# A change to a kernel

A Trainium2 kernel in Tile. Each change is traced through the code before it is run; then its result is given, and at the end why.

## The inputs

From the reference program:

~~~python
D_MODEL = 1024
BATCH = 1
SEQ = 1024
DEPTH = 1
F32 = jnp.float32
GRID_W = 64
CTX_LEN = 256
CHUNK = 64
EPS = 1e-6
MASK_LOG = -1e4
F_FLOOR = 1e-6
HG_HEADS = 4
HG_DK = 128
HG_DV = 128
HG_FDIM = HG_HEADS * HG_DK
HG_WIDTH = HG_HEADS * HG_DV
GLA_HEADS = 4
GLA_DK = 64
GLA_DV = 128
GLA_KEY = GLA_HEADS * GLA_DK
GLA_WIDTH = GLA_HEADS * GLA_DV
GLA_LOWRANK = 16
GLA_NORMALIZER = 16.0
GDN_HEADS = 8
GDN_DK = 128
GDN_DV = 128
GDN_KEY = GDN_HEADS * GDN_DK
GDN_WIDTH = GDN_HEADS * GDN_DV
CONV_K = 3
D_MIX = HG_WIDTH + GLA_WIDTH + GDN_WIDTH
IN_LAYOUT = (
    ("hg_q", HG_FDIM), ("hg_f", 2 * HG_FDIM), ("hg_i", HG_WIDTH), ("hg_gate", HG_WIDTH),
    ("gla_q", GLA_KEY), ("gla_k", GLA_KEY), ("gla_v", GLA_WIDTH), ("gla_gk", 2 * GLA_LOWRANK),
    ("gla_gate", GLA_WIDTH),
    ("gdn_qkv", 2 * GDN_KEY + GDN_WIDTH), ("gdn_a", 2 * GDN_HEADS), ("gdn_b", 2 * GDN_HEADS),
    ("gdn_gate", GDN_WIDTH),
)
IN_SIZES = tuple(size for _, size in IN_LAYOUT)
def setup_inputs(seed: int = 0) -> dict:
    key = jax.random.key(seed)
    ks = jax.random.split(key, 17)
    nrm = lambda k, shape, s: s * jax.random.normal(k, shape, F32)
    dt = jnp.exp(jax.random.uniform(ks[15], (DEPTH, 2, GDN_HEADS), F32,
                                    math.log(1e-3), math.log(1e-1)))
    return {
        "x": nrm(ks[0], (BATCH, SEQ, D_MODEL), 1.0),
        "c": nrm(ks[1], (BATCH, D_MODEL), 1.0),
        "ctx": nrm(ks[2], (BATCH, CTX_LEN, D_MODEL), 1.0),
        "c_ctx": nrm(ks[3], (D_MODEL,), 1.0),
        "w_ada": nrm(ks[4], (DEPTH, D_MODEL, 3 * D_MODEL), 0.5 * D_MODEL ** -0.5),
        "b_ada": nrm(ks[5], (DEPTH, 3 * D_MODEL), 0.02),
        "norm_pre": 1.0 + nrm(ks[6], (DEPTH, D_MODEL), 0.02),
        "norm_post": 1.0 + nrm(ks[7], (DEPTH, D_MODEL), 0.02),
        "w_in": nrm(ks[8], (DEPTH, D_MODEL, N_IN), D_MODEL ** -0.5),
        "hg_lb_logits": nrm(ks[9], (DEPTH, 2, HG_FDIM), 0.5),
        "gla_w_gk2": nrm(ks[10], (DEPTH, 2, GLA_LOWRANK, GLA_KEY), GLA_LOWRANK ** -0.5),
        "gla_b_gk2": nrm(ks[11], (DEPTH, 2, GLA_KEY), 0.1),
        "gdn_conv_w": nrm(ks[12], (DEPTH, CONV_K, 2 * GDN_KEY + GDN_WIDTH), CONV_K ** -0.5),
        "gdn_a_log": jnp.log(jax.random.uniform(ks[13], (DEPTH, 2, GDN_HEADS), F32, 1.0, 16.0)),
        "gdn_dt_bias": jnp.log(jnp.expm1(dt)),
        "out_norm_w": 1.0 + nrm(ks[14], (DEPTH, D_MIX), 0.02),
        "w_out": nrm(ks[16], (DEPTH, D_MIX, D_MODEL), D_MIX ** -0.5),
    }
def setup_inputs(seed=0):
    import zlib
    import numpy as np
    out = dict(_drawn_inputs(seed))
    spreads = {}
    factors = {'ctx': 4.004,
     'c_ctx': 6.455,
     'norm_pre': 6.141,
     'norm_post': 8.0,
     'gla_b_gk2': 8.0,
     'out_norm_w': 8.0}
    for name, (base, spread) in spreads.items():
        noise = np.random.default_rng([zlib.crc32(name.encode()), seed]).standard_normal(out[name].shape)
        drawn = base * np.exp(spread * noise) if base else spread * noise
        out[name] = __import__('jax').numpy.asarray(drawn.astype(out[name].dtype))
    for name, factor in factors.items():
        out[name] = (out[name] * factor).astype(out[name].dtype)
    return out
~~~

## The kernel

This version passes the check below. Parts that the changes do not touch are left out, as marked.

~~~python
from contextlib import ExitStack
import concourse.bass as bass
import concourse.tile as tile
from concourse import mybir
from concourse._compat import with_exitstack
F32 = mybir.dt.float32
F32R = mybir.dt.float32r
BF16 = mybir.dt.bfloat16
U8 = mybir.dt.uint8
AF = mybir.ActivationFunctionType
ALU = mybir.AluOpType
AX = mybir.AxisListType
PSUM = bass.MemoryType.PSUM
DRAM = bass.MemoryType.DRAM
EPS = 1e-6
F_FLOOR = 1e-6
D = 1024
KB = 8
NL = 1024
NC = 256
NT = NL + NC
CL = NL // 128
CT = NT // 128
SEGS = ((0, 512), (512, 512), (1024, 256))
LSEGS = ((0, 512), (512, 512))
O_HQ, O_HF, O_HI, O_HG = 0, 512, 1536, 2048
O_GQ, O_GK, O_GV, O_GLR, O_GG = 2560, 2816, 3072, 3584, 3616
O_DQ, O_DK, O_DV, O_DA, O_DG = 4128, 5152, 6176, 7200, 7232
ORDER = ([8, 9] + list(range(8)), [9, 8] + list(range(7, -1, -1)))
def ap(base, off, dims):
    return bass.AP(base.tensor, base.offset + off, [list(base.ap[0])] + [list(d) for d in dims])
@with_exitstack
def trunk_kernel(ctx: ExitStack, tc: tile.TileContext, x, c, ctxt, c_ctx, w_ada, b_ada, norm_pre,
# ... lines 34 to 37 left out
    def dump(name, t):
        if name in dbg:
            nc.sync.dma_start(out=dbg[name], in_=t)
    V, S, G, T = nc.vector, nc.scalar, nc.gpsimd, nc.tensor
    def pool(es, name, bufs=1, side="right", space=None):
        kw = dict(name=name, bufs=bufs)
        if space is None:
            kw.update(side=side, reuse_waits="tile")
        else:
            kw.update(space=space)
        return es.enter_context(tc.tile_pool(**kw))
    hps, gps = ExitStack(), ExitStack()
    hp = pool(hps, "hp", side="left")
    wp = pool(hps, "wp", 4, side="left")
# ... lines 52 to 55 left out
    po = pool(ctx, "po", 2, space=PSUM)
    dram = pool(ctx, "dram", 2, space=DRAM)
    dramu = pool(ctx, "dramu", 1, space=DRAM)
    def bank(shape, dt=F32):
        return mm.tile(shape, dt, tag="mm", name="mmt")
    kf = cst.tile([128, 2 * 128], F32, name="kf")
    nc.sync.dma_start(out=kf, in_=k_f32[:, 0:256])
    ident, ones = kf[:, 0:128], kf[:, 128:256]
    lmask = cst.tile([128, 7, 128], U8, name="lmask")
    sel = cst.tile([48, 16], BF16, name="sel")
    idb = cst.tile([128, 128], BF16, name="idb")
    V.tensor_copy(idb, ident)
    zb = cst.tile([1, 1], BF16, name="zb")
    V.memset(zb, 0.0)
    dmask = cst.tile([128, 3, 128], BF16, name="dmask")
    u_dram = dramu.tile([16, 128, NL], F32, name="u_dram")
    lr_dram = dramu.tile([32, NT], F32, name="lr_dram")
    hT = hp.tile([128, KB, NT], F32R, name="hT")
    hL = hp.tile([128, KB, NT], BF16, name="hL")
    pc = cst.tile([128, 140], F32, name="pc")
    modA = cst.tile([128, KB, 2], F32, name="modA")
    modB = cst.tile([128, KB, 2], F32, name="modB")
    cond = cst.tile([128, KB, 2], F32, name="cond")
# ... lines 79 to 85 left out
    onwh = cst.tile([128, 16], F32, name="onwh")
    lbA = cst.tile([128, 8], F32, name="lbA")
    lbB = cst.tile([128, 8], F32, name="lbB")
    ssall = cst.tile([128, 16, CL], F32, name="ssall")
    rqall = cst.tile([128, 8, CL], F32, name="rqall")
    def rsqrt(pl, dst, src, n, tag):
        s = pl.tile([128, n], F32, tag=tag + "s", name=tag + "s")
        S.activation(s, src, AF.Sqrt)
        V.reciprocal(dst, s)
        V.tensor_tensor(s, dst, dst, op=ALU.mult)
        V.tensor_tensor(s, s, src, op=ALU.mult)
        V.tensor_scalar(s, s, -0.5, 1.5, op0=ALU.mult, op1=ALU.add)
        V.tensor_tensor(dst, dst, s, op=ALU.mult)
    def load_w(cols, n, nk=KB):
        parts = []
        hk = 512 // n if n >= 128 else 4
        for j in range(KB // hk):
            whi = wp.tile([128, hk, n], F32R, tag="whi", name="whi")
            wlo = wp.tile([128, hk, n], F32R, tag="wlo", name="wlo")
            whb = wp.tile([128, hk, n], BF16, tag="whb", name="whb")
            wr = wp.tile([128, hk, n], F32, tag="wr", name="wr", bufs=2)
# ... lines 107 to 116 left out
    def proj_cm(w, n, t0, nt):
        ps = pj.tile([n, nt], F32, tag="pj", name="pjt")
        for k in range(KB):
            T.matmul(ps, w[k][0], hT[:, k, t0:t0 + nt], start=(k == 0), stop=False)
            T.matmul(ps, w[k][2], hL[:, k, t0:t0 + nt], start=False, stop=False)
            T.matmul(ps, w[k][1], hT[:, k, t0:t0 + nt], start=False, stop=(k == KB - 1))
        return ps
    def proj_tm(w, n, t0):
        ps = pj.tile([128, n], F32, tag="pj", name="pjt")
        for k in range(KB):
            T.matmul(ps, hT[:, k, t0:t0 + 128], w[k][0], start=(k == 0), stop=False)
            T.matmul(ps, hT[:, k, t0:t0 + 128], w[k][1], start=False, stop=False)
            T.matmul(ps, hL[:, k, t0:t0 + 128], w[k][2], start=False, stop=(k == KB - 1))
        return ps
    with ExitStack() as es:
# ... lines 132 to 134 left out
        tri = ep.tile([128, 2, 128], F32, name="tri")
# ... lines 136 to 139 left out
        r1 = ep.tile([128, 128], F32, name="r1")
        r2 = ep.tile([12, 128], F32, name="r2")
# ... lines 142 to 153 left out
        ct = ep.tile([128, 16], F32, name="ct")
        S.activation(ct, c_c, AF.Tanh, scale=0.5)
        V.tensor_scalar(ct, ct, 0.5, 0.5, op0=ALU.mult, op1=ALU.add)
        V.tensor_tensor(cond.rearrange("p k s -> p s k"), ct.rearrange("p (s k) -> p s k", s=2),
                        c_c.rearrange("p (s k) -> p s k", s=2), op=ALU.mult)
        xT = ep.tile([128, KB, NT], F32, name="xT")
        ssx = ep.tile([128, CT], F32, name="ssx")
        rx = ep.tile([128, CT], F32, name="rx")
        def x_tile(i):
            xt = e4.tile([128, D], F32, tag="xt", name="xt")
            src = x[0, i * 128:(i + 1) * 128, :] if i < CL else ctxt[0, (i - CL) * 128:(i - CL + 1) * 128, :]
            nc.sync.dma_start(out=xt, in_=src)
            jk = e2.tile([128, D], BF16, tag="jk", name="jk")
# ... lines 167 to 179 left out
        for jj in range(8):
            wa = e4.tile([128, KB, 256], F32, tag="wa", name="wa")
# ... lines 182 to 191 left out
        V.scalar_tensor_tensor(modA, modA, 1.0, npb, op0=ALU.add, op1=ALU.mult)
        km = ep.tile([128, 7 * 128 + 16], F32, name="km")
        nc.scalar.dma_start(out=km, in_=k_f32[:, 512:512 + 7 * 128 + 16])
        for (t0, n) in SEGS:
            s = 0 if t0 < NL else 1
            if t0:
                for i in range(t0 // 128, (t0 + n) // 128):
                    x_tile(i)
            for k in range(KB):
                S.activation(hT[:, k, t0:t0 + n], xT[:, k, t0:t0 + n], AF.Identity,
                             scale=modA[:, k, s:s + 1], bias=modB[:, k, s:s + 1])
                V.tensor_scalar(xT[:, k, t0:t0 + n], xT[:, k, t0:t0 + n], modA[:, k, s:s + 1],
                                modB[:, k, s:s + 1], op0=ALU.mult, op1=ALU.add)
                e = G if k % 4 == 3 else V
                e.tensor_tensor(hL[:, k, t0:t0 + n], xT[:, k, t0:t0 + n],
                                hT[:, k, t0:t0 + n].bitcast(F32), op=ALU.subtract)
        V.tensor_copy(lmask, km[:, 0:7 * 128].rearrange("p (l t) -> p l t", l=7))
        V.tensor_copy(sel, km[0:48, 7 * 128:7 * 128 + 16])
        V.tensor_scalar(onwh, onw_c, 0.5, None, op0=ALU.mult)
        lw = ep.tile([128, 8], F32, name="lw")
        lr = ep.tile([128, 8], F32, name="lr")
        V.tensor_tensor(lw, lb_c, lb_c, op=ALU.subtract)
        S.activation(lw, lw, AF.Exp)
        V.reciprocal(lr, lw)
        V.tensor_tensor(lw, lw, lr, op=ALU.mult)
        V.tensor_tensor(lw, lw, lw, op=ALU.subtract)
        V.tensor_scalar(lbB, lw, -0.5, 0.5, op0=ALU.mult, op1=ALU.add)
        V.tensor_tensor(lbA, lw, lbB, op=ALU.add)
    sl = pool(ctx, "sl")
    tp = pool(ctx, "tp", 2)
    def merge(*streams):
        live = [[t0, j, g] for j, (t0, g) in enumerate(streams)]
        while live:
            live.sort()
            t, j, g = live[0]
            try:
                live[0][0] = t + next(g)
            except StopIteration:
                live.pop(0)
    def s10(shape, name, tag):
        return sl.tile(shape, F32, tag=tag, name=name, bufs=2 if tag == "KK" else 1)
    def s9(shape, name):
        return sl.tile(shape, F32, tag="s9", name=name, bufs=2)
    def gate_proj(goff, sg):
        w = load_w([(goff, 128)], 128)
        for (t0, n) in LSEGS:
            ps = proj_cm(w, 128, t0, n)
            th = tp.tile([128, 512], F32, tag="th", name="th")
            S.activation(th, ps, AF.Tanh, scale=0.5)
            g = tp.tile([128, 512], F32, tag="sg", name="sg")
            V.scalar_tensor_tensor(g, th, 1.0, ps, op0=ALU.add, op1=ALU.mult)
            sg.append(g)
            yield 1.1e-2 * n
    def finish(hidx, Ops, sg):
        pss = bank([128, CL])
        for g in range(2):
            sq = tp.tile([128, 512], F32, tag="th", name="sq")
            S.activation(sq, Ops[g], AF.Square)
            for j in range(4):
                T.matmul(pss[:, 4 * g + j:4 * g + j + 1], sq[:, j * 128:(j + 1) * 128], ones[:, 0:1], start=True, stop=True)
            V.scalar_tensor_tensor(sg[g], Ops[g], onwh[:, hidx:hidx + 1], sg[g], op0=ALU.mult, op1=ALU.mult)
            nc.gpsimd.dma_start(out=u_dram[hidx, :, 512 * g:512 * g + 512], in_=sg[g])
            yield 1.0
        V.tensor_copy(ssall[:, hidx, :], pss)
    gp = pool(gps, "gp", side="left")
    td2 = pool(gps, "td2", 2, side="left")
    TFb = [gp.tile([128, 2, 5, 128], F32, name=f"TF{j}") for j in range(3)]
    TN = gp.tile([128, 2, CT, 64], F32, name="TN")
    for t in TFb + [TN]:
        G.memset(t, 0.0)
    nbcol = gp.tile([128, CT, 16], F32, name="nbcol")
    abias = gp.tile([128, CT, 16], F32, name="abias")
    beta = gp.tile([128, CT, 16], F32, name="beta")
    neb = gp.tile([128, CT, 16], F32, name="neb")
    kgs = gp.tile([128, CT, 16], F32, name="kgs")
    dend = gp.tile([128, CT, 16], F32, name="dend")
    Bsp = gp.tile([48, NT + NL], BF16, name="Bsp")
    def delta_gates():
        w = load_w([(O_DA, 32), (O_GLR, 32)], 64)
        abT = s10([32, NT], "abT", "A")
        for (t0, n) in SEGS:
            ps = proj_cm(w, 64, t0, n)
            S.copy(abT[:, t0:t0 + n], ps[0:32])
            l2 = tp.tile([64, 512], F32, tag="th", name="l2")
            S.copy(l2[32:64, 0:n], ps[32:64])
            nc.gpsimd.dma_start(out=lr_dram[:, t0:t0 + n], in_=l2[32:64, 0:n])
        big = s10([128, 8, CT, 32], "big", "UU")
        tri = td2.tile([128, 2, 128], F32, tag="Dt", name="tri")
        nc.scalar.dma_start(out=tri, in_=k_f32[:, 256:512].rearrange("p (a b) -> p a b", a=2))
        Z, y, z1, z2 = (big[:, j] for j in range(4))
        g, bcol, eb, rem = (big[:, 4 + j // 2, :, 16 * (j % 2):16 * (j % 2) + 16] for j in range(4))
        spl = td2.tile([128, CT, 3, 16], BF16, tag="spl", name="spl", bufs=1)
        dtb = td2.tile([128, 2, 16], F32, tag="dtb", name="dtb", bufs=1)
        pt = bank([128, CT, 32])
        for i in range(CT):
            T.transpose(pt[:, i, :], abT[:, i * 128:(i + 1) * 128], ident[0:32, 0:32])
        nc.scalar.dma_start(out=dtb[:, 0, :], in_=gdn_dt_bias.rearrange("o d h -> o (d h)").broadcast_to([128, 16]))
        nc.scalar.dma_start(out=dtb[:, 1, :], in_=gdn_a_log.rearrange("o d h -> o (d h)").broadcast_to([128, 16]))
        ea = dtb[:, 1, :]
        S.activation(ea, ea, AF.Exp)
        V.tensor_tensor(Z[:, :, 0:16], pt[:, :, 0:16], dtb[:, 0:1, :].broadcast_to([128, CT, 16]), op=ALU.add)
        V.tensor_scalar(Z[:, :, 16:32], pt[:, :, 16:32], -1.0, None, op0=ALU.mult)
        S.activation(beta, Z[:, :, 16:32], AF.Tanh, scale=-0.5)
        V.tensor_scalar(beta, beta, 0.5, 0.5, op0=ALU.mult, op1=ALU.add)
        V.scalar_tensor_tensor(y, Z, -1.0, Z, op0=ALU.mult, op1=ALU.max)
        S.activation(y, y, AF.Exp, scale=-1.0)
        V.tensor_scalar(z1, y, 2.0, None, op0=ALU.add)
        V.reciprocal(z1, z1)
        V.tensor_tensor(z1, z1, y, op=ALU.mult)
        V.tensor_tensor(z2, z1, z1, op=ALU.mult)
# ... lines 302 to 304 left out
        V.scalar_tensor_tensor(y, y, 1.0, z1, op0=ALU.add, op1=ALU.mult)
        V.tensor_scalar(Z, Z, 0.0, None, op0=ALU.max)
        V.scalar_tensor_tensor(Z, y, 2.0, Z, op0=ALU.mult, op1=ALU.add)
        V.scalar_tensor_tensor(g, Z[:, :, 0:16], -1.0, ea[:, None, :].broadcast_to([128, CT, 16]),
                               op0=ALU.mult, op1=ALU.mult)
        pb = bank([128, CT, 16])
        T.matmul(pb[:, :, 0:8], tri[:, 0, :], g[:, :, 0:8], start=True, stop=True)
        T.matmul(pb[:, :, 8:16], tri[:, 1, :], g[:, :, 8:16], start=True, stop=True)
        V.tensor_copy(bcol, pb)
        pb2 = bank([128, CT, 16])
        T.matmul(pb2, ones, g, start=True, stop=True)
        S.activation(dend, pb2, AF.Exp)
        V.tensor_tensor(kgs, pb2, bcol, op=ALU.subtract)
# ... lines 318 to 323 left out
        V.tensor_scalar(neb[:, :, 8:16], eb[:, :, 8:16], -1.0, None, op0=ALU.mult)
        for j, src in enumerate((bcol, eb)):
            V.tensor_copy(spl[:, :, 0, :], src)
            V.tensor_tensor(rem, src, spl[:, :, 0, :], op=ALU.subtract)
            V.tensor_copy(spl[:, :, 1, :], rem)
            V.tensor_tensor(rem, rem, spl[:, :, 1, :], op=ALU.subtract)
# ... lines 330 to 335 left out
    def conv_silu(w, blk, t0, n, dst=None):
        ps = proj_cm(w, 128, t0, n)
        L = 64 if t0 < NL else NC
        yv = tp.tile([128, 512], F32, tag="yv", name="yv")[:, 0:n]
        S.activation(yv, ps, AF.Copy, scale=conv_c[:, 1, blk:blk + 1])
# ... lines 341 to 346 left out
        th = tp.tile([128, 512], F32, tag="th", name="th")[:, 0:n]
        S.activation(th, yv, AF.Tanh, scale=0.5)
        dst = yv if dst is None else dst
        V.scalar_tensor_tensor(dst, th, 1.0, yv, op0=ALU.add, op1=ALU.mult)
        return dst
    def row_bcast(dst, h, d, j, i, start, stop):
        T.matmul(dst, sel[:, 8 * d + h:8 * d + h + 1].broadcast_to([48, 128]), Bsp[:, j * NT + i * 128:j * NT + (i + 1) * 128],
                 start=start, stop=stop)
    def delta_k(h, st):
        KK = s10([128, 2 * NT], "KK", "KK")
        kh = KK[:, 0:NT]
        ktok = KK[:, NT:2 * NT].rearrange("p (c k) -> p c k", k=128)
        ss = td2.tile([128, CT], F32, tag="ss", name="ss")
        rr = td2.tile([128, CT], F32, tag="rr", name="rr")
        w = load_w([(O_DK + 128 * h, 128)], 128)
        for (t0, n) in SEGS:
            raw = conv_silu(w, 8 + h, t0, n)
            pt = bank([128, 4, 128])
            c0, nc_ = t0 // 128, n // 128
            for j in range(nc_):
                T.transpose(pt[:, j, :], raw[:, j * 128:(j + 1) * 128], ident)
            S.copy(ktok[:, c0:c0 + nc_, :], pt[:, 0:nc_, :])
            for j in range(nc_):
                jk = td2.tile([128, 128], BF16, tag="jk", name="jk")
                S.activation(jk, ktok[:, c0 + j, :], AF.Square, accum_out=ss[:, c0 + j:c0 + j + 1])
            yield 1.2e-2 * n
        V.tensor_scalar(ss, ss, 4 * EPS, None, op0=ALU.add)
        rsqrt(td2, rr, ss, CT, "rk")
        for c0 in range(0, CT, 4):
            nc_ = min(4, CT - c0)
            V.tensor_tensor(ktok[:, c0:c0 + nc_], ktok[:, c0:c0 + nc_],
                            rr[:, c0:c0 + nc_].unsqueeze(2).broadcast_to([128, nc_, 128]), op=ALU.mult)
            pt = bank([128, 4, 128])
            for j in range(nc_):
                T.transpose(pt[:, j, :], ktok[:, c0 + j, :], ident)
            S.copy(kh[:, c0 * 128:(c0 + nc_) * 128], pt[:, 0:nc_, :].rearrange("p a b -> p (a b)"))
            yield 1.5
        st["kh"], st["ktok"] = kh, ktok
    def delta_qv(h, st):
        VQ = s9([128, NT + NL], "VQ")
        vtok = VQ[:, 0:NT].rearrange("p (c k) -> p c k", k=128)
        qT = VQ[:, NT:NT + NL]
        sq_ = td2.tile([128, CL], F32, tag="ssq", name="ssq")
        w = load_w([(O_DV + 128 * h, 128)], 128)
        for (t0, n) in SEGS:
            raw = conv_silu(w, 16 + h, t0, n)
            pt = bank([128, 4, 128])
            c0, nc_ = t0 // 128, n // 128
            for j in range(nc_):
                T.transpose(pt[:, j, :], raw[:, j * 128:(j + 1) * 128], ident)
            S.activation(vtok[:, c0:c0 + nc_, :], pt[:, 0:nc_, :], AF.Copy, scale=0.5)
            yield 1.2e-2 * n
        w = load_w([(O_DQ + 128 * h, 128)], 128)
        for (t0, n) in LSEGS:
            conv_silu(w, h, t0, n, qT[:, t0:t0 + n])
            sq = tp.tile([128, 512], F32, tag="th", name="sq")
            S.activation(sq, qT[:, t0:t0 + n], AF.Square)
            pq = bank([128, 4])
            for j in range(4):
                T.matmul(pq[:, j:j + 1], sq[:, j * 128:(j + 1) * 128], ones[:, 0:1], start=True, stop=True)
            V.tensor_scalar(sq_[:, t0 // 128:t0 // 128 + 4], pq, 128.0, 4 * EPS * 128.0, op0=ALU.mult, op1=ALU.add)
            yield 1.2e-2 * n
        rsqrt(td2, rqall[:, h, :], sq_, CL, "rq")
        st["vtok"], st["qT"] = vtok, qT
        st["sg"] = []
        yield from gate_proj(O_DG + 128 * h, st["sg"])
    def delta_solve(h, st):
        kh = st["kh"]
        A = s10([128, 2, CT, 128], "A", "A")
        for i in [8, 9, 0, 7, 1, 6, 2, 5, 3, 4]:
            br = bank([128, 3, 128])
            T.matmul(br[:, 0:2, :], idb, dmask[:, 0:2, :], start=True, stop=False)
            for d in range(2):
                row_bcast(br[:, d, :], h, d, 0, i, False, d == 1)
            ksl = kh[:, i * 128:(i + 1) * 128]
            T.matmul(br[:, 2, :], ksl, ksl, start=True, stop=True)
            Dt = td2.tile([128, 2, 128], F32, tag="Dt", name="Dt", bufs=2)
            S.activation(Dt[:, 0, :], br[:, 0, :], AF.Exp, scale=-1.0, bias=abias[:, i, h:h + 1])
            S.activation(Dt[:, 1, :], br[:, 1, :], AF.Exp, bias=abias[:, i, 8 + h:9 + h])
            s0, s1 = ORDER[0].index(i), ORDER[1].index(i)
            V.tensor_tensor(ap(A, s0 * 128, [[(CT + s1 - s0) * 128, 2], [1, 128]]), Dt,
                            br[:, 2:3, :].broadcast_to([128, 2, 128]), op=ALU.mult)
            yield 1.5
        ud = dram.tile([4, 2 * CT, 32, 32], F32, tag="ud", name="ud")
        td = dram.tile([2, 4, 2 * CT, 32, 32], F32, tag="td", name="td")
        for q in range(4):
            nc.sync.dma_start(out=ud[q].rearrange("d i j -> i d j"),
                              in_=A[32 * q:32 * q + 32, :, :, 32 * q:32 * q + 32].rearrange("p d c j -> p (d c) j"))
        UU = s10([80, 2, 32, 32], "UU", "UU")
        U, U2 = UU[:, 0], UU[:, 1]
        nc.sync.dma_start(out=U, in_=ud.rearrange("q d i j -> (q d) i j"))
        yield 6.0
        V.memset(ap(U, 0, [[33, 32]]), 1.0)
        for i in range(1, 32):
            V.tensor_tensor(U2[:, 0:i, 0:i], ap(U, 0, [[1, i], [32, i]]),
                            U[:, i:i + 1, 0:i].broadcast_to([80, i, i]), op=ALU.mult)
            V.tensor_reduce(U[:, i, 0:i], U2[:, 0:i, 0:i], axis=AX.X, op=ALU.add, negate=True)
            yield 0.3 + 2.2e-3 * i * i
        nc.sync.dma_start(out=td[0].rearrange("q d i j -> (q d) i j"), in_=U)
        V.tensor_copy(U2, U.rearrange("p a b -> p b a"))
        nc.sync.dma_start(out=td[1].rearrange("q d i j -> (q d) i j"), in_=U2)
        yield 6.0
        TFg = [TFb[(2 * h + g) % 3] for g in range(2)]
        st["TFg"] = TFg
        for g in range(2):
            for q in range(4):
                rows = slice(32 * q, 32 * q + 32)
                nc.sync.dma_start(out=TFg[g][rows, 0, :, 32 * q:32 * q + 32],
                                  in_=td[1, q, 5 * g:5 * g + 5].rearrange("c i j -> i c j"))
                nc.sync.dma_start(out=TFg[g][rows, 1, :, 32 * q:32 * q + 32],
                                  in_=td[0, q, CT + 5 * g:CT + 5 * g + 5].rearrange("c i j -> i c j"))
                if g == 0:
                    c64 = 32 * (q % 2)
                    nc.scalar.dma_start(out=TN[rows, 0, :, c64:c64 + 32], in_=td[0, q, 0:CT].rearrange("c i j -> i c j"))
                    nc.scalar.dma_start(out=TN[rows, 1, :, c64:c64 + 32], in_=td[1, q, CT:2 * CT].rearrange("c i j -> i c j"))
        for g in range(2):
            s0 = 5 * g
            ss = slice(s0, s0 + 5)
            TF = TFg[g]
            for d in range(2):
                py = bank([128, 5, 32])
                for s in range(5):
                    for j in range(2):
                        a, b = 64 * j, 64 * j + 32
                        tt = TF[b:b + 32, 0, s, b:b + 32] if d == 0 else TN[b:b + 32, 1, s0 + s, 32:64]
                        T.matmul(py[a:a + 32, s, :], A[b:b + 32, d, s0 + s, a:a + 32], tt, start=True, stop=True)
                ys = td2.tile([128, 5, 32], F32, tag="ys", name="ys", bufs=1)
                for j in range(2):
                    S.activation(ys[64 * j:64 * j + 32], py[64 * j:64 * j + 32], AF.Copy, scale=-1.0)
                pz = bank([128, 5, 32])
                for s in range(5):
                    for j in range(2):
                        a, b = 64 * j, 64 * j + 32
                        tn = TN[a:a + 32, 0, s0 + s, 0:32] if d == 0 else TF[a:a + 32, 1, s, a:a + 32]
                        T.matmul(pz[a:a + 32, s, :], tn, ys[a:a + 32, s, :], start=True, stop=True)
                        T.matmul(pz[b:b + 32, s, :], ys[a:a + 32, s, :], tn, start=True, stop=True)
                for j in range(2):
                    a, b = 64 * j, 64 * j + 32
                    if d == 0:
                        V.tensor_copy(TF[a:a + 32, 0, :, b:b + 32], pz[a:a + 32])
                        S.copy(TN[b:b + 32, 0, ss, 0:32], pz[b:b + 32])
                    else:
                        V.tensor_copy(TN[a:a + 32, 1, ss, 32:64], pz[a:a + 32])
                        S.copy(TF[b:b + 32, 1, :, a:a + 32], pz[b:b + 32])
                yield 3.0
            pz = bank([128, 5, 64])
            for d in range(2):
                py = bank([64, 5, 64])
                for s in range(5):
                    tt = TF[64:128, 0, s, 64:128] if d == 0 else TN[64:128, 1, s0 + s, :]
                    T.matmul(py[:, s, :], A[64:128, d, s0 + s, 0:64], tt, start=True, stop=True)
                ys = td2.tile([64, 5, 64], F32, tag="ys2", name="ys2", bufs=1)
                S.activation(ys, py, AF.Copy, scale=-1.0)
                for s in range(5):
                    if d == 0:
                        T.matmul(pz[0:64, s, :], TN[0:64, 0, s0 + s, :], ys[:, s, :], start=True, stop=True)
                    else:
                        T.matmul(pz[64:128, s, :], ys[:, s, :], TF[0:64, 1, s, 0:64], start=True, stop=True)
            V.tensor_copy(TF[0:64, 0, :, 64:128], pz[0:64])
            V.tensor_copy(TF[64:128, 1, :, 0:64], pz[64:128])
            yield 4.0
    def delta_scan(h, st):
        TFg, kh, ktok, vtok, qT = (st[n] for n in ("TFg", "kh", "ktok", "vtok", "qT"))
        Ops = [po.tile([128, 512], F32, tag="po", name="po") for _ in range(2)]
        for g in range(2):
            T.matmul(Ops[g], zb.broadcast_to([1, 128]), zb.broadcast_to([1, 512]), start=True, stop=False)
        cb = [ch.tile([128, 3, 128], F32, tag=f"ch{d}", name=f"ch{d}") for d in range(2)]
        left = [8, 8]
# ... lines 515 to 518 left out
        vb = [[None] * CT for _ in range(2)]
        def small(tag, bufs):
            return td2.tile([128, 128], F32, tag=tag, name=tag, bufs=bufs)
        def prep(step):
            for d in range(2):
                i = ORDER[d][step]
                dh = 8 * d + h
                if d == 0:
                    vb[d][step] = small("vb", 2)
                    G.tensor_scalar(vb[d][step], vtok[:, i, :], beta[:, i, h:h + 1], None, op0=ALU.mult)
                else:
                    vb[d][step] = vtok[:, i, :]
                if step < CT - 1:
                    kg[d][step] = small(f"kg{d}", 2)
                    G.tensor_scalar(kg[d][step], ktok[:, i, :], kgs[:, i, dh:dh + 1], None, op0=ALU.mult)
        def pgen(step):
            for d in range(2):
                i = ORDER[d][step]
                br = bank([128, 3, 128])
                T.matmul(br[:, 0, :], idb, dmask[:, 2 - d, :], start=True, stop=False)
                row_bcast(br[:, 0, :], h, d, 0, i, False, True)
                row_bcast(br[:, 2, :], h, d, 1, i, True, True)
                qs = qT[:, i * 128:(i + 1) * 128]
                T.matmul(br[:, 1, :], kh[:, i * 128:(i + 1) * 128], qs, start=True, stop=True)
                t = td2.tile([128, 2, 128], F32, tag="Pq", name="Pq", bufs=4)
                pq[d][step] = t
# ... lines 545 to 547 left out
        def chain(step):
            r = [None, None]
            for d in range(2):
                i = ORDER[d][step]
                r[d] = vb[d][step]
                if step:
                    T.matmul(cb[d][:, 0, :], kh[:, i * 128:(i + 1) * 128], Sx[d][step], start=True, stop=True)
            for d in range(2):
                i = ORDER[d][step]
                dh = 8 * d + h
                if step:
                    r[d] = small("rt", 2)
                    V.scalar_tensor_tensor(r[d], cb[d][:, 0, :], neb[:, i, dh:dh + 1], vb[d][step], op0=ALU.mult, op1=ALU.add)
            for d in range(2):
                T.matmul(cb[d][:, 1, :], TFg[step // 5][:, d, step % 5, :], r[d], start=True, stop=True)
            for d in range(2):
                i = ORDER[d][step]
                vn[d][step] = small(f"vn{d}", 2)
                S.activation(vn[d][step], cb[d][:, 1, :], AF.Copy, scale=1.0 if d == 0 else beta[:, i, 8 + h:9 + h])
            if step == CT - 1:
                return
            for d in range(2):
                T.matmul(cb[d][:, 2, :], kg[d][step], vn[d][step], start=True, stop=True)
            for d in range(2):
                i = ORDER[d][step]
                dh = 8 * d + h
                Sx[d][step + 1] = small(f"S{d}", 3)
                if step:
                    V.scalar_tensor_tensor(Sx[d][step + 1], Sx[d][step], dend[:, i, dh:dh + 1], cb[d][:, 2, :],
                                           op0=ALU.mult, op1=ALU.add)
                else:
                    V.tensor_copy(Sx[d][step + 1], cb[d][:, 2, :])
        def output(step):
            for d in range(2):
                i = ORDER[d][step]
                g, js = i // 4, slice((i % 4) * 128, (i % 4) * 128 + 128)
                left[g] -= 1
                T.matmul(Ops[g][:, js], Sx[d][step], pq[d][step][:, 1, :], start=False, stop=False)
                T.matmul(Ops[g][:, js], vn[d][step], pq[d][step][:, 0, :], start=False, stop=(left[g] == 0))
        prep(0)
        for step in range(CT):
# ... lines 589 to 593 left out
            if step >= 3:
                output(step - 1)
            yield 5.0
        output(CT - 1)
        yield 2.0
        yield from finish(8 + h, Ops, st["sg"])
    def delta_front(h, st):
        yield from delta_k(h, st)
        yield from delta_solve(h, st)
    delta_gates()
    st = {}
    merge((0, delta_front(0, st)), (38, delta_qv(0, st)))
    for h in range(8):
        nx = {}
        if h < 7:
            merge((0, delta_scan(h, st)), (0, delta_front(h + 1, nx)), (38, delta_qv(h + 1, nx)))
        else:
            merge((0, delta_scan(h, st)))
        st = nx
    gps.close()
    hx = pool(hps, "hx", side="left")
    def linear_scan(q, Fd, K, heads):
        Q = s9([128, 2, NL], "Q")
        kd = hx.tile([128, NL], F32, tag="Kp", name="kd", bufs=2)
        V.tensor_tensor(Q, q[:, None, :].broadcast_to([128, 2, NL]), Fd[:, :, 0:NL], op=ALU.mult)
        G.tensor_tensor(kd, K[:, 0, 0:NL], K[:, 1, 0:NL], op=ALU.add)
        AA = s9([128, 2, CL, 128], "AA")
        for n, (p0, pk, _, _, _) in enumerate(heads):
            for g in range(2):
                pa = bank([128, 4, 128])
                for j in range(4):
                    t0 = (4 * g + j) * 128
                    T.matmul(pa[:, j, :], kd[p0:p0 + pk, t0:t0 + 128], q[p0:p0 + pk, t0:t0 + 128],
                             start=True, stop=True)
                S.copy(AA[:, n, 4 * g:4 * g + 4, :], pa)
        m = 1
        lev = 0
        while m < 128:
            Kp = hx.tile([128, NL], F32, tag="Kp", name="Kp", bufs=2)
            nb = NL // (2 * m)
            S.copy(Kp.rearrange("p (b d i) -> p b d i", d=2, i=m),
                   ap(K, NT, [[2 * m, nb], [m - NT, 2], [1, m]]))
            for n, (p0, pk, _, _, _) in enumerate(heads):
                for g in range(2):
                    pa = bank([128, 4, 128])
                    for j in range(4):
                        t0 = (4 * g + j) * 128
                        T.matmul(pa[:, j, :], Kp[p0:p0 + pk, t0:t0 + 128],
                                 ap(Q[p0:p0 + pk, :, :], t0, [[2 * m, 64 // m], [NL + m, 2], [1, m]]),
                                 start=True, stop=True)
                    V.copy_predicated(AA[:, n, 4 * g:4 * g + 4, :],
                                      lmask[:, lev:lev + 1, :].broadcast_to([128, 4, 128]), pa)
            qv = ap(Q, 0, [[2 * m, nb], [NL + m, 2], [1, m]])
            V.tensor_tensor(qv, qv, ap(Fd, m, [[2 * m, nb], [NT - m, 2], [0, m]]), op=ALU.mult)
            nbt = NT // (2 * m)
            kv = ap(K, m, [[2 * m, nbt], [NT - m, 2], [1, m]])
            V.tensor_tensor(kv, kv, ap(Fd, 0, [[2 * m, nbt], [NT + m, 2], [0, m]]), op=ALU.mult)
            fl = ap(Fd, 0, [[NT, 2], [2 * m, nbt]])
            V.tensor_tensor(fl, fl, ap(Fd, m, [[NT, 2], [2 * m, nbt]]), op=ALU.mult)
            m *= 2
            lev += 1
        SS = hx.tile([128, 2, CL, 128], F32, name="SS")
        for d in range(2):
            order = ORDER[1 - d]
            Sp = None
            for step in range(CT - 1):
# ... lines 660 to 662 left out
                kt = tp.tile([128, 128], F32, tag="rt", name="kt")
                S.copy(kt, pt)
                pd = bank([128, 128])
                for (p0, pk, vt, _, _) in heads:
                    T.matmul(pd[p0:p0 + pk, :], kt[:, p0:p0 + pk], vt[:, i, :], start=True, stop=True)
                Sn = SS[:, d, order[step + 1], :] if step else hx.tile([128, 128], F32, tag="S0", name="Sc", bufs=3)
                if Sp is None:
                    V.tensor_copy(Sn, pd)
                else:
                    V.scalar_tensor_tensor(Sn, Sp, Fd[:, d, i * 128:i * 128 + 1], pd, op0=ALU.mult, op1=ALU.add)
                Sp = Sn
        for n, (p0, pk, vt, hidx, goff) in enumerate(heads):
            sg = []
            merge((0, gate_proj(goff, sg)))
            Ops = []
            for g in range(2):
                o = po.tile([128, 512], F32, tag="po", name="po")
# ... lines 680 to 688 left out
    def v_pair(off):
        w = load_w([(off, 256)], 256)
        vt = s10([128, CT, 256], "vp", "UU")
        for i in range(CT):
            ps = proj_tm(w, 256, i * 128)
            S.copy(vt[:, i, :], ps)
        return vt
    vt = None
    for h in range(4):
        if h % 2 == 0:
            vt = v_pair(O_HI + 128 * h)
        q = hx.tile([128, NL], F32, tag="q", name="q")
        w = load_w([(O_HQ + 128 * h, 128)], 128)
        for (t0, n) in LSEGS:
            ps = proj_cm(w, 128, t0, n)
            th = tp.tile([128, 512], F32, tag="th", name="th")
            xs = tp.tile([128, 512], F32, tag="yv", name="xs")
# ... lines 706 to 709 left out
        K = s10([128, 2, NT], "K", "A")
        for d in range(2):
# ... lines 712 to 714 left out
            for (t0, n) in SEGS:
                ps = proj_cm(w, 128, t0, n)
                th = tp.tile([128, 512], F32, tag="th", name="th")
# ... lines 718 to 723 left out
    w2 = hx.tile([32, 2, 256], F32, name="w2")
    lrT = hx.tile([32, NT], F32, name="lrT")
# ... lines 726 to 729 left out
    for p in range(2):
        vt = v_pair(O_GV + 256 * p)
        q = hx.tile([128, NL], F32, tag="q", name="q")
# ... lines 733 to 737 left out
        K = s10([128, 2, NT], "K", "A")
# ... lines 739 to 743 left out
        for d in range(2):
            e = 1 - d
            j = 2 * d + p
            for (t0, n) in SEGS:
                ps = pj.tile([128, n], F32, tag="pj", name="pjt")
# ... lines 749 to 751 left out
                xs = tp.tile([128, 512], F32, tag="yv", name="xs")
# ... lines 753 to 762 left out
    y = f1.tile([128, CL, D], F32, name="y")
    rc = f1.tile([128, 16, CL], F32, name="rc")
    def row_scales(h0, hn, rq):
        v = ssall[:, h0:h0 + hn, :]
        if rq:
            V.tensor_tensor(v, v, rqall, op=ALU.mult)
            V.tensor_tensor(v, v, rqall, op=ALU.mult)
        V.tensor_scalar(v, v, 1.0 / 128, EPS, op0=ALU.mult, op1=ALU.add)
        rsqrt(f1, rc[:, h0:h0 + hn, :].rearrange("p a b -> p (a b)"), v.rearrange("p a b -> p (a b)"), hn * CL, "rc")
        if rq:
            V.tensor_tensor(rc[:, h0:h0 + hn, :], rc[:, h0:h0 + hn, :], rqall, op=ALU.mult)
# ... lines 774 to 776 left out
    for hidx in heads:
        wr = f2.tile([128, D], F32, tag="wr2", name="wr2", bufs=1)
        wo = f2.tile([128, D], F32R, tag="wo", name="wo")
        woh = f2.tile([128, D], F32R, tag="woh", name="woh")
        ur = f2.tile([128, NL], F32, tag="ur", name="ur", bufs=1)
        uu = f2.tile([128, NL], F32R, tag="uu", name="uu")
        uh = f2.tile([128, NL], F32R, tag="uh", name="uh")
# ... lines 784 to 786 left out
        G.tensor_tensor(wo, wr, woh.bitcast(F32), op=ALU.subtract)
        S.copy(uh, ur)
        G.tensor_tensor(uu, ur, uh.bitcast(F32), op=ALU.subtract)
        for i in range(CL):
            for nh in range(2):
                ps = pj.tile([128, 512], F32, tag="pj", name="pjt")
# ... lines 793 to 801 left out
    with ExitStack() as es:
# ... lines 803 to 814 left out
        V.tensor_tensor(ng, ng, bg, op=ALU.mult)
        ms = f1.tile([128, CL], F32, name="ms")
        rm = f1.tile([128, CL], F32, name="rm")
# ... lines 818 to 828 left out
def shape_constants():
    import numpy as np
    s = np.arange(128)[:, None]
    t = np.arange(128)[None, :]
    f = [np.eye(128), np.ones((128, 128)), s <= t, s >= t]
    for lev in range(7):
        m = 1 << lev
        f.append(((s // (2 * m)) == (t // (2 * m))) & ((s // m) != (t // m)))
    f.append((s < 48) & (s % 16 == np.arange(16)[None, :]))
    return np.concatenate(f, axis=1).astype(np.float32)
_INS = ['x', 'c', 'ctx', 'c_ctx', 'w_ada', 'b_ada', 'norm_pre', 'norm_post', 'w_in', 'hg_lb_logits',
        'gla_w_gk2', 'gla_b_gk2', 'gdn_conv_w', 'gdn_a_log', 'gdn_dt_bias', 'out_norm_w', 'w_out']
_OUTS = [((1, 1024, 1024), 'float32')]
def kernel(**inputs):
# ... lines 843 to 850 left out
    for name, a in [(n, inputs[n]) for n in _INS] + [("k_f32", kf)]:
        a = _np.ascontiguousarray(a)
        arrays[f"in_{name}_dram"] = a
        args.append(nc.dram_tensor(f"in_{name}_dram", a.shape, _mybir.dt.from_np(a.dtype), kind="ExternalInput").ap())
    for i, (shape, dtype) in enumerate(_OUTS):
        dt = _mybir.dt.from_np(_np.dtype(dtype))
        args.append(nc.dram_tensor(f"out_{i}_dram", shape, dt, kind="ExternalOutput").ap())
# ... lines 858 to 863 left out
~~~

## The check

Each version is built for the chip and then run in the instruction-level simulator with its race detector on. The run must end, and the outputs must be finite and agree with the reference within bounds. A version can fail by a data race, a semaphore race, a deadlock, NaN or inf, wrong values, a read of memory that it has not written, or a refusal by the build. The simulator fills memory that was never written with NaN and refuses most reads of bytes that still belong to an earlier tile. Tile gives a tile its slot at its first write; tiles of one tag take their slots in the order in which the code first writes them, while other ready work may be reordered; a deadlock over slots is found when the kernel is built.

## Change 1, to the kernel above

~~~diff
--- before.py
+++ after.py
@@ -255,10 +255,10 @@
         V.tensor_copy(ssall[:, hidx, :], pss)
     gp = pool(gps, "gp", side="left")
     td2 = pool(gps, "td2", 2, side="left")
-    TFb = [gp.tile([128, 2, 5, 128], F32, name=f"TF{j}") for j in range(3)]
-    TN = gp.tile([128, 2, CT, 64], F32, name="TN")
-    for t in TFb + [TN]:
-        G.memset(t, 0.0)
+    TFb = gp.tile([128, 15, 2, 128], F32, name="TFb")
+    TN = gp.tile([128, CT, 2, 64], F32, name="TN")
+    G.memset(TFb, 0.0)
+    G.memset(TN, 0.0)
     nbcol = gp.tile([128, CT, 16], F32, name="nbcol")
     abias = gp.tile([128, CT, 16], F32, name="abias")
     beta = gp.tile([128, CT, 16], F32, name="beta")
@@ -408,11 +408,9 @@
             yield 1.2e-2 * n
         rsqrt(td2, rqall[:, h, :], sq_, CL, "rq")
         st["vtok"], st["qT"] = vtok, qT
-        st["sg"] = []
-        yield from gate_proj(O_DG + 128 * h, st["sg"])
     def delta_solve(h, st):
         kh = st["kh"]
-        A = s10([128, 2, CT, 128], "A", "A")
+        A = s10([128, CT, 2, 128], "A", "A")
         for i in [8, 9, 0, 7, 1, 6, 2, 5, 3, 4]:
             br = bank([128, 3, 128])
             T.matmul(br[:, 0:2, :], idb, dmask[:, 0:2, :], start=True, stop=False)
@@ -424,52 +422,58 @@
             S.activation(Dt[:, 0, :], br[:, 0, :], AF.Exp, scale=-1.0, bias=abias[:, i, h:h + 1])
             S.activation(Dt[:, 1, :], br[:, 1, :], AF.Exp, bias=abias[:, i, 8 + h:9 + h])
             s0, s1 = ORDER[0].index(i), ORDER[1].index(i)
-            V.tensor_tensor(ap(A, s0 * 128, [[(CT + s1 - s0) * 128, 2], [1, 128]]), Dt,
+            V.tensor_tensor(ap(A, s0 * 256, [[128 + (s1 - s0) * 256, 2], [1, 128]]), Dt,
                             br[:, 2:3, :].broadcast_to([128, 2, 128]), op=ALU.mult)
             yield 1.5
-        ud = dram.tile([4, 2 * CT, 32, 32], F32, tag="ud", name="ud")
-        td = dram.tile([2, 4, 2 * CT, 32, 32], F32, tag="td", name="td")
+        ud = dram.tile([4, CT, 2, 32, 32], F32, tag="ud", name="ud")
+        tf = dram.tile([4, CT, 2, 32, 32], F32, tag="tf", name="tf")
+        tn = dram.tile([4, CT, 2, 32, 32], F32, tag="tn", name="tn")
         for q in range(4):
-            nc.sync.dma_start(out=ud[q].rearrange("d i j -> i d j"),
-                              in_=A[32 * q:32 * q + 32, :, :, 32 * q:32 * q + 32].rearrange("p d c j -> p (d c) j"))
-        UU = s10([80, 2, 32, 32], "UU", "UU")
+            nc.sync.dma_start(out=ud[q].rearrange("c d i j -> i (c d) j"),
+                              in_=A[32 * q:32 * q + 32, :, :, 32 * q:32 * q + 32].rearrange("p c d j -> p (c d) j"))
+        UU = s10([104, 2, 32, 32], "UU", "UU")
         U, U2 = UU[:, 0], UU[:, 1]
-        nc.sync.dma_start(out=U, in_=ud.rearrange("q d i j -> (q d) i j"))
+        V.memset(U[32:64], 0.0)
+        for d in range(2):
+            nc.sync.dma_start(out=U[64 * d:64 * d + 40], in_=ud[:, :, d].rearrange("q c i j -> (q c) i j"))
         yield 6.0
         V.memset(ap(U, 0, [[33, 32]]), 1.0)
         for i in range(1, 32):
             V.tensor_tensor(U2[:, 0:i, 0:i], ap(U, 0, [[1, i], [32, i]]),
-                            U[:, i:i + 1, 0:i].broadcast_to([80, i, i]), op=ALU.mult)
+                            U[:, i:i + 1, 0:i].broadcast_to([104, i, i]), op=ALU.mult)
             V.tensor_reduce(U[:, i, 0:i], U2[:, 0:i, 0:i], axis=AX.X, op=ALU.add, negate=True)
             yield 0.3 + 2.2e-3 * i * i
-        nc.sync.dma_start(out=td[0].rearrange("q d i j -> (q d) i j"), in_=U)
+        def store(dst, d, src):
+            nc.sync.dma_start(out=dst[:, :, d].rearrange("q c i j -> (q c) i j"), in_=src[64 * d:64 * d + 40])
+        store(tf, 1, U)
+        store(tn, 0, U)
         V.tensor_copy(U2, U.rearrange("p a b -> p b a"))
-        nc.sync.dma_start(out=td[1].rearrange("q d i j -> (q d) i j"), in_=U2)
+        store(tf, 0, U2)
+        store(tn, 1, U2)
         yield 6.0
-        TFg = [TFb[(2 * h + g) % 3] for g in range(2)]
-        st["TFg"] = TFg
-        for g in range(2):
+        p0 = 10 * h % 15
+        parts = [(0, 10)] if p0 <= 5 else [(0, 5), (5, 5)]
+        for (c, n) in parts:
             for q in range(4):
-                rows = slice(32 * q, 32 * q + 32)
-                nc.sync.dma_start(out=TFg[g][rows, 0, :, 32 * q:32 * q + 32],
-                                  in_=td[1, q, 5 * g:5 * g + 5].rearrange("c i j -> i c j"))
-                nc.sync.dma_start(out=TFg[g][rows, 1, :, 32 * q:32 * q + 32],
-                                  in_=td[0, q, CT + 5 * g:CT + 5 * g + 5].rearrange("c i j -> i c j"))
-                if g == 0:
-                    c64 = 32 * (q % 2)
-                    nc.scalar.dma_start(out=TN[rows, 0, :, c64:c64 + 32], in_=td[0, q, 0:CT].rearrange("c i j -> i c j"))
-                    nc.scalar.dma_start(out=TN[rows, 1, :, c64:c64 + 32], in_=td[1, q, CT:2 * CT].rearrange("c i j -> i c j"))
-        for g in range(2):
-            s0 = 5 * g
+                rows, c64 = slice(32 * q, 32 * q + 32), 32 * (q % 2)
+                p = (p0 + c) % 15
+                nc.sync.dma_start(out=TFb[rows, p:p + n, :, 32 * q:32 * q + 32].rearrange("p c d j -> p (c d) j"),
+                                  in_=tf[q, c:c + n].rearrange("c d i j -> i (c d) j"))
+                if c == 0:
+                    nc.sync.dma_start(out=TN[rows, :, :, c64:c64 + 32].rearrange("p c d j -> p (c d) j"),
+                                      in_=tn[q].rearrange("c d i j -> i (c d) j"))
+        st["TF"] = [TFb[:, (p0 + s) % 15] for s in range(CT)]
+        for s0 in (0, 5):
             ss = slice(s0, s0 + 5)
-            TF = TFg[g]
+            p = (p0 + s0) % 15
+            TF = TFb[:, p:p + 5]
             for d in range(2):
                 py = bank([128, 5, 32])
                 for s in range(5):
                     for j in range(2):
                         a, b = 64 * j, 64 * j + 32
-                        tt = TF[b:b + 32, 0, s, b:b + 32] if d == 0 else TN[b:b + 32, 1, s0 + s, 32:64]
-                        T.matmul(py[a:a + 32, s, :], A[b:b + 32, d, s0 + s, a:a + 32], tt, start=True, stop=True)
+                        tt = TF[b:b + 32, s, 0, b:b + 32] if d == 0 else TN[b:b + 32, s0 + s, 1, 32:64]
+                        T.matmul(py[a:a + 32, s, :], A[b:b + 32, s0 + s, d, a:a + 32], tt, start=True, stop=True)
                 ys = td2.tile([128, 5, 32], F32, tag="ys", name="ys", bufs=1)
                 for j in range(2):
                     S.activation(ys[64 * j:64 * j + 32], py[64 * j:64 * j + 32], AF.Copy, scale=-1.0)
@@ -477,36 +481,36 @@
                 for s in range(5):
                     for j in range(2):
                         a, b = 64 * j, 64 * j + 32
-                        tn = TN[a:a + 32, 0, s0 + s, 0:32] if d == 0 else TF[a:a + 32, 1, s, a:a + 32]
-                        T.matmul(pz[a:a + 32, s, :], tn, ys[a:a + 32, s, :], start=True, stop=True)
-                        T.matmul(pz[b:b + 32, s, :], ys[a:a + 32, s, :], tn, start=True, stop=True)
+                        t1 = TN[a:a + 32, s0 + s, 0, 0:32] if d == 0 else TF[a:a + 32, s, 1, a:a + 32]
+                        T.matmul(pz[a:a + 32, s, :], t1, ys[a:a + 32, s, :], start=True, stop=True)
+                        T.matmul(pz[b:b + 32, s, :], ys[a:a + 32, s, :], t1, start=True, stop=True)
                 for j in range(2):
                     a, b = 64 * j, 64 * j + 32
                     if d == 0:
-                        V.tensor_copy(TF[a:a + 32, 0, :, b:b + 32], pz[a:a + 32])
-                        S.copy(TN[b:b + 32, 0, ss, 0:32], pz[b:b + 32])
+                        V.tensor_copy(TF[a:a + 32, :, 0, b:b + 32], pz[a:a + 32])
+                        S.copy(TN[b:b + 32, ss, 0, 0:32], pz[b:b + 32])
                     else:
-                        V.tensor_copy(TN[a:a + 32, 1, ss, 32:64], pz[a:a + 32])
-                        S.copy(TF[b:b + 32, 1, :, a:a + 32], pz[b:b + 32])
+                        V.tensor_copy(TN[a:a + 32, ss, 1, 32:64], pz[a:a + 32])
+                        S.copy(TF[b:b + 32, :, 1, a:a + 32], pz[b:b + 32])
                 yield 3.0
             pz = bank([128, 5, 64])
             for d in range(2):
                 py = bank([64, 5, 64])
                 for s in range(5):
-                    tt = TF[64:128, 0, s, 64:128] if d == 0 else TN[64:128, 1, s0 + s, :]
-                    T.matmul(py[:, s, :], A[64:128, d, s0 + s, 0:64], tt, start=True, stop=True)
+                    tt = TF[64:128, s, 0, 64:128] if d == 0 else TN[64:128, s0 + s, 1, :]
+                    T.matmul(py[:, s, :], A[64:128, s0 + s, d, 0:64], tt, start=True, stop=True)
                 ys = td2.tile([64, 5, 64], F32, tag="ys2", name="ys2", bufs=1)
                 S.activation(ys, py, AF.Copy, scale=-1.0)
                 for s in range(5):
                     if d == 0:
-                        T.matmul(pz[0:64, s, :], TN[0:64, 0, s0 + s, :], ys[:, s, :], start=True, stop=True)
+                        T.matmul(pz[0:64, s, :], TN[0:64, s0 + s, 0, :], ys[:, s, :], start=True, stop=True)
                     else:
-                        T.matmul(pz[64:128, s, :], ys[:, s, :], TF[0:64, 1, s, 0:64], start=True, stop=True)
-            V.tensor_copy(TF[0:64, 0, :, 64:128], pz[0:64])
-            V.tensor_copy(TF[64:128, 1, :, 0:64], pz[64:128])
+                        T.matmul(pz[64:128, s, :], ys[:, s, :], TF[0:64, s, 1, 0:64], start=True, stop=True)
+            V.tensor_copy(TF[0:64, :, 0, 64:128], pz[0:64])
+            V.tensor_copy(TF[64:128, :, 1, 0:64], pz[64:128])
             yield 4.0
     def delta_scan(h, st):
-        TFg, kh, ktok, vtok, qT = (st[n] for n in ("TFg", "kh", "ktok", "vtok", "qT"))
+        TF, kh, ktok, vtok, qT = (st[n] for n in ("TF", "kh", "ktok", "vtok", "qT"))
         Ops = [po.tile([128, 512], F32, tag="po", name="po") for _ in range(2)]
         for g in range(2):
             T.matmul(Ops[g], zb.broadcast_to([1, 128]), zb.broadcast_to([1, 512]), start=True, stop=False)
@@ -559,7 +563,7 @@
                     r[d] = small("rt", 2)
                     V.scalar_tensor_tensor(r[d], cb[d][:, 0, :], neb[:, i, dh:dh + 1], vb[d][step], op0=ALU.mult, op1=ALU.add)
             for d in range(2):
-                T.matmul(cb[d][:, 1, :], TFg[step // 5][:, d, step % 5, :], r[d], start=True, stop=True)
+                T.matmul(cb[d][:, 1, :], TF[step][:, d, :], r[d], start=True, stop=True)
             for d in range(2):
                 i = ORDER[d][step]
                 vn[d][step] = small(f"vn{d}", 2)
@@ -597,19 +601,24 @@
         output(CT - 1)
         yield 2.0
         yield from finish(8 + h, Ops, st["sg"])
-    def delta_front(h, st):
-        yield from delta_k(h, st)
-        yield from delta_solve(h, st)
+    def delta_side(h, st):
+        if h < 8:
+            yield from delta_qv(h, st[h])
+        yield 18.0
+        if h < 7:
+            yield from delta_k(h + 1, st[h + 1])
+        if h < 8:
+            st[h]["sg"] = []
+            yield from gate_proj(O_DG + 128 * h, st[h]["sg"])
     delta_gates()
-    st = {}
-    merge((0, delta_front(0, st)), (38, delta_qv(0, st)))
+    st = [{} for _ in range(9)]
+    merge((0, delta_k(0, st[0])))
+    merge((0, delta_solve(0, st[0])), (15, delta_side(0, st)))
     for h in range(8):
-        nx = {}
         if h < 7:
-            merge((0, delta_scan(h, st)), (0, delta_front(h + 1, nx)), (38, delta_qv(h + 1, nx)))
+            merge((0, delta_scan(h, st[h])), (0, delta_solve(h + 1, st[h + 1])), (8, delta_side(h + 1, st)))
         else:
-            merge((0, delta_scan(h, st)))
-        st = nx
+            merge((0, delta_scan(h, st[h])))
     gps.close()
     hx = pool(hps, "hx", side="left")
     def linear_scan(q, Fd, K, heads):
~~~

### Trace

1. Hunks in order.
 - `TFb` becomes one tile [128,15,2,128] and `TN` becomes [128,CT,2,64], with two memsets.
 - `delta_qv` loses `gate_proj`.
 - `A` becomes [128,CT,2,128] and its `ap` changes.
 - `ud`, `tf`, `tn` are DRAM tiles [4,CT,2,32,32].
 - `UU` has 104 partitions, with d=1 at partition 64.
 - TF and TN loads merge (c d), on the sync queue. The block solve is reindexed and the scan reads `TF[step][:, d, :]`.
 - `delta_side` replaces `delta_front`. It runs `delta_k` one head earlier and the gate last. `st` is a list of 9.

2. `A` write: offset `s0*256`, step `128+(s1-s0)*256`. For i=8, s0=0 and s1=1, giving offsets 0 and 384 = 1*256+128. For i=9, s0=1 and s1=0, giving 256 with step -128, so 128 = 0*256+128. For i=7, s0=9 and s1=2, giving 2304-1664=640=2*256+128. For i=3, s0=5 and s1=6, giving 1280 and 1664. Each (slot, d) is written once over the ten trips. Is a negative step legal? It sits in a free dimension, and its magnitude is at most 1664. The Trainium skill's SBUF page reports a VectorE read with a backward step as exact, and says nothing of a backward write. The kernel also builds `ap(K, NT, [[2*m, nb], [m - NT, 2], [1, m]])`, a read with step -1279, so the builder accepts a negative step in a free dimension of that read. The backward write keeps a small residual doubt.

3. The stores to `ud`: A's c stride is 256 and d stride 128, so (c d) merges to 20 blocks of step 128. In `ud[q]`, c is 2048 and d is 1024, which also merges. Reading `ud[:, :, d]`: the q stride is 20480 = 10*2048, so (q c) is 40 rows of step 2048. Those rows go to partitions 0..39 and 64..103.

4. Are partitions 40..63 read unwritten? `V.memset(U[32:64], 0.0)` covers 32..63 before the d=0 DMA overwrites 32..39. These overlap in one tile, so a dependency orders them. The memset starts on a quadrant boundary. The diagonal memset and the 31 trips cover 104 partitions from 0. On rows 40..63 the data is zero plus a unit diagonal, so it stays finite. At i=1, `U2[:, 0:1, 0:1]` is written before it is reduced. At i=31 the inputs are rows 0..30 and row 31, all loaded. `U2` is fully rewritten by the transposing copy before its stores. No unwritten read exists.

5. Orientation. Before, TF d=0 took `td[1]` (transposed) and d=1 took `td[0]`. TN was the reverse. Now `store(tf,1,U)`, `store(tf,0,U2)`, `store(tn,0,U)` and `store(tn,1,U2)` give the same. Both d halves of `tf` and `tn` are written before the merged reads, which Tile's access tracking orders. The name `tn` is now the DRAM tile, and the old loop local is renamed `t1`, so nothing shadows it.

6. Ring positions. h=0: p0=0, part (0,10). h=1: p0=10, parts at 10..14 and at (10+5)%15=0..4. h=2: p0=5, covering 5..14. h=3: 0 again. A block `p:p+5` never crosses 15. The TFb (c d) merge has c stride 256 and d stride 128. TN has 128 and 64. Blocks that must stay zero (d=0 lower, d=1 upper, and the unused TN quarter) are still never written after the memsets. The others are rewritten before the level that reads them.

7. Does solve(h+1) overwrite TF entries that scan(h) still needs? For h=0, its second half lands on 0..4, which scan steps 0..4 read. In `merge`, the solve emits the A loop from 0 to 15, then 6, then 31 trips totalling 9.3+0.0022*10416=32.2, then 6. The TF DMAs are emitted at about 59.2. Scan's last step is emitted at 45 and output(9) at 50. Some scan lines are left out, but all of them lie inside those chunks. The reads precede the writes in program order, and the WAR is tracked within one tile.

8. The tag `KK` has two slots. During scan(h), KK(h) and KK(h+1) are live, and side(h+1) now writes KK(h+2). Can that come before scan(h)'s last read and make a cycle? Side starts at 8. `delta_qv` yields 15.36+12.288, reaching 35.648, then `yield 18.0` gives 53.648. Scan's `kh` and `ktok` uses end by 50. Solve(h+1) reads KK(h+1), a different slot. The first write of KK(h+2) therefore follows all readers of KK(h), and the `yield 18.0` is what secures this. In the first merge only KK(0) and KK(1) exist.

9. `sg` tiles: two slots, held by head h until `finish` at 52 and 53. For h+1<7, the gate runs at 53.648+15.36+4.5=73.5. For side(7) there is no `delta_k`, so the gate starts at 53.648. Slot 0 was last used at 52 and slot 1 at 53, both earlier in program order. The margin is 0.648 but deterministic.

10. `pss` in `finish` holds a bank from 52 to 54. In between, side emits one `delta_k` chunk at 53.648 with a single `bank`, and the solve emits none (its trips end near 53.2, then only stores and a copy). The level-two solve already holds `pz` beside `py`, so at least two banks exist. No cycle arises.

11. Other slots. VQ(h+1) takes the slot of VQ(h-1), whose scan is complete. `A` and `UU` are single, and their previous solve ended in the earlier merge. `load_w` calls are now sequential in one generator. Its body is partly left out, but its use is no denser. TFb is 15*256*4=15360 bytes, equal to three times 5120, and TN is unchanged. UU remains 8192 bytes within a 10240-byte tag.

12. State names. Solve(h+1) reads `st["kh"]` set by side(h) in the previous merge. For head 0, `merge((0, delta_k(0, st[0])))` sets it. Scan(h) reads TF, vtok, qT and sg, all set one merge earlier. Side goes up to h=7 and touches st[7] only. Scan(7) has its `sg`.

13. Matmul operands keep their partition ranges: A[64:128] with TF[64:128], and `t1` with `ys` on a:a+32. Only free offsets change. `V.tensor_copy(TF[0:64, :, 0, 64:128], pz[0:64])` matches at [64,5,64].

14. Weighing: no fault is met. The riskiest new access is the early KK(h+2) write, closed by `yield 18.0`, which puts it at 53.648 against reads ending by 50. Next is the negative-step write to `A`, whose addresses check out. The forecast is a pass.

Verdict before the run: it passes the check (chance of passing: 88 in 100).

### Result

The version passed the check.

## Why change 1 passed

A near version deadlocked:

~~~text
DeadlockException: Deadlock detected!
Tile po_3218 (needed by I-3220, InstMatmult from kernel.py::511) is waiting for a slot of tag 'po' (without tag= or offset=, a tile's tag is its name) of pool 'po' (bufs=2); all of that tag's slots are held by po_1915, po_1916.
Tile sg_2680 (needed by I-2681, InstTensorScalarPtr from kernel.py::242) is waiting for a slot of tag 'sg' (without tag= or offset=, a tile's tag is its name) of pool 'tp' (bufs=2); all of that tag's slots are held by sg_1467, sg_1500.
[cut]
~~~

From that version to this one (the hunks that bear on the fault; 6 others are left out):

~~~diff
--- before.py
+++ after.py
@@ -409,9 +409,7 @@
         rsqrt(td2, rqall[:, h, :], sq_, CL, "rq")
         st["vtok"], st["qT"] = vtok, qT
-        st["sg"] = []
-        yield from gate_proj(O_DG + 128 * h, st["sg"])
     def delta_solve(h, st):
         kh = st["kh"]
-        A = s10([128, 2, CT, 128], "A", "A")
+        A = s10([128, CT, 2, 128], "A", "A")
         for i in [8, 9, 0, 7, 1, 6, 2, 5, 3, 4]:
             br = bank([128, 3, 128])
@@ -600,7 +605,10 @@
         if h < 8:
             yield from delta_qv(h, st[h])
+        yield 18.0
         if h < 7:
-            yield 8.0
             yield from delta_k(h + 1, st[h + 1])
+        if h < 8:
+            st[h]["sg"] = []
+            yield from gate_proj(O_DG + 128 * h, st[h]["sg"])
     delta_gates()
     st = [{} for _ in range(9)]
~~~

The easiest place to break is tag `sg` of pool `tp`, which has two slots. Head h's pair stays live until `finish`, emitted at 52 and 53 on the merge clock.

In the near version the gate still stood inside `delta_qv`. Side(h+1) starts at 8 and `delta_qv` yields 27.648 before the gate, so the gate was emitted at 35.648, ahead of that `finish`. This takes the start of 8 from this version, since none of the printed hunks alters the merge lines. The message fits: `sg_2680` waits while `sg_1467` and `sg_1500` hold both slots, and `po_3218` waits behind `po_1915` and `po_1916`, which `finish` also reads. The message does not name the heads; that they are consecutive is likely.

Here `yield from gate_proj(O_DG + 128 * h, st[h]["sg"])` stands last in `delta_side`, after `yield 18.0`. It is emitted at 73.508, or at 53.648 for side(7), which has no `delta_k`. Both follow 53. The passing kernel had started `delta_qv` at 38, putting its gate at 65.648.

The stated check says that tiles of one tag are first written in code order, and the message shows the new pair waiting on the old one. A wait alone is not a deadlock, and the message is cut before whatever else closes the ring. Emitting the new pair after the old pair's last use removes the reported wait on `sg`.

`yield 18.0` also puts KK(h+2) at 53.648, after the scan's chunks up to 50.

The trace in hindsight. The forecast was right. Step 9 decided it: two `sg` slots, `finish` at 52 and 53, the gate at 73.508 or 53.648. Step 8 closed the KK slots: 8+27.648+18=53.648 against 50. Step 14 ranked the KK write as riskiest and left `sg` out; the near run broke on `sg`.

Recounts of the `A` offsets, 10416, 59.215, the ring positions and 15360 bytes agree.

Steps 7 and 8 rested on scan lines left out, step 10 on an unprinted bank count and step 11 partly on the body of `load_w`. The pass settles in the checker the backward write to `A` and the bank doubt; a chip run of either is not run.

To carry over. When merged generators are reordered, compute for each shared tag the clock of the new head's first write and of the old head's last use, including the last head, which skips a stage.
